# A change to a kernel

A Trainium2 kernel in Tile for eight cores. Each change is traced through the code before it is run; then its result is given, and at the end why.

## The inputs

From the reference program:

~~~python
D_MODEL = 2048
BATCH = 1
SEQ = 256
DEPTH = 1
HEAD_DIM = 128
ATTN_WIDTH = 3 * D_MODEL // 4
N_ATTN_HEADS = ATTN_WIDTH // HEAD_DIM
ATTN_GROUPS = ((128, 1), (512, 4), (2048, 16))
N_GROUPS = len(ATTN_GROUPS)
HEADS_PER_GROUP = N_ATTN_HEADS // N_GROUPS
ATTN_OUT_WIDTH = HEADS_PER_GROUP * HEAD_DIM
BAND = 128
ROPE_THETA = 10000.0
POOL_WIDTH = D_MODEL // 4
POOL_WINDOWS = (2, 4, 8, 16)
POOL_GROUP = POOL_WIDTH // len(POOL_WINDOWS)
IN_WIDTH = 3 * ATTN_WIDTH + POOL_WIDTH + 2 * D_MODEL
PEER_HEADS = 8
PEER_QUERY_DIM = 256
PEER_HALF = PEER_QUERY_DIM // 2
PEER_N_KEYS = 128
PEER_N_EXPERTS = PEER_N_KEYS * PEER_N_KEYS
PEER_TOPK = 16
PEER_CHUNK = 128
EPS = 1e-6
kernel_name = 'hybrid_dilated_pool_peer_block'
_drawn_inputs = setup_float32
def setup_float32(seed: int = 0) -> dict:
    key = jax.random.key(0)
    ks = jax.random.split(key, 17)
    f32 = jnp.float32
    def nrm(k, shape, scale):
        return jax.random.normal(k, shape, f32) * scale
    n_pool = len(POOL_WINDOWS)
    return {
        'x': nrm(ks[0], (BATCH, SEQ, D_MODEL), 1.0),
        'c': nrm(ks[1], (BATCH, D_MODEL), 1.0),
        'ada_w': nrm(ks[2], (DEPTH, D_MODEL, 6 * D_MODEL), 0.5 * D_MODEL ** -0.5),
        'ada_b': nrm(ks[3], (DEPTH, 6 * D_MODEL), 0.02),
        'norm1_g': 1.0 + nrm(ks[4], (DEPTH, D_MODEL), 0.02),
        'w_in': nrm(ks[5], (DEPTH, D_MODEL, IN_WIDTH), D_MODEL ** -0.5),
        'pool_mix': nrm(ks[6], (DEPTH, n_pool, POOL_GROUP, POOL_GROUP), POOL_GROUP ** -0.5),
        'pool_scale': 1.0 + nrm(ks[7], (DEPTH, POOL_WIDTH), 0.1),
        'w_attn_branch': nrm(ks[8], (DEPTH, ATTN_OUT_WIDTH, D_MODEL), ATTN_OUT_WIDTH ** -0.5),
        'w_pool_branch': nrm(ks[9], (DEPTH, POOL_WIDTH, D_MODEL), POOL_WIDTH ** -0.5),
        'w_out': nrm(ks[10], (DEPTH, D_MODEL, D_MODEL), D_MODEL ** -0.5),
        'norm2_g': 1.0 + nrm(ks[11], (DEPTH, D_MODEL), 0.02),
        'peer_wq': nrm(ks[12], (DEPTH, D_MODEL, PEER_HEADS * PEER_QUERY_DIM), D_MODEL ** -0.5),
        'peer_keys': nrm(ks[13], (DEPTH, PEER_HEADS, 2, PEER_N_KEYS, PEER_HALF), PEER_HALF ** -0.5),
        'peer_down': nrm(ks[14], (DEPTH, PEER_N_EXPERTS, D_MODEL), D_MODEL ** -0.5),
        'peer_up': nrm(ks[15], (DEPTH, PEER_N_EXPERTS, D_MODEL), PEER_HEADS ** -0.5),
        'final_g': 1.0 + nrm(ks[16], (D_MODEL,), 0.02),
    }
def setup_float32(seed=0):
    import zlib
    import numpy as np
    out = dict(_drawn_inputs(seed))
    spreads = {}
    factors = {'ada_b': 3.561, 'norm1_g': 8.0, 'pool_scale': 3.413, 'norm2_g': 26.863, 'final_g': 8.316}
    for name, (base, spread) in spreads.items():
        noise = np.random.default_rng([zlib.crc32(name.encode()), seed]).standard_normal(out[name].shape)
        drawn = base * np.exp(spread * noise) if base else spread * noise
        out[name] = jnp.asarray(drawn.astype(out[name].dtype))
    for name, factor in factors.items():
        out[name] = (out[name] * factor).astype(out[name].dtype)
    return out
def setup_inputs():
    return {k: jnp.asarray(v).astype(jnp.bfloat16) for k, v in setup_float32(0).items()}
~~~

## The kernel

This version passes the check below.

~~~python
import numpy as np
from concourse import mybir, bass
F16 = mybir.dt.float16
F32 = mybir.dt.float32
BF = mybir.dt.bfloat16
U32 = mybir.dt.uint32
U16 = mybir.dt.uint16
A = mybir.AluOpType
AF = mybir.ActivationFunctionType
G = [list(range(8))]
EPS = 1e-6
AX = mybir.AxisListType
def input_shard_spec():
    m = ("core_a", "core_b", "hbm")
    return {
        "x": (None, m, None),
        "w_attn_branch": (None, None, m),
        "w_pool_branch": (None, None, m),
        "w_out": (None, m, None),
        "peer_wq": (None, None, m),
        "peer_keys": (None, m, None, None, None),
        "peer_down": (None, m, None),
        "peer_up": (None, m, None),
    }
def _tables():
    inv = 10000.0 ** (-np.arange(64, dtype=np.float64) / 64)
    ang = np.arange(256)[None, :] * inv[:, None]
    cos = np.concatenate([np.cos(ang)] * 2, 0) - 1.0
    sin = np.concatenate([-np.sin(ang), np.sin(ang)], 0)
    rope = np.concatenate([cos, sin], 1).astype(np.float16)
    per = np.zeros((8, 128, 132), np.float32)
    for c in range(8):
        t = np.arange(32 * c, 32 * c + 32)
        per[c, :, 0:128] = np.stack([1.0 / np.minimum(t + 1, w) for w in (2, 4, 8, 16)]).reshape(1, 128)
        per[c, :, 128] = c < 4
        per[c, :, 129] = c >= 4
        per[c, :, 130] = c < 6
        per[c, :, 131] = 32 * c + np.arange(128) % 32
    m16 = np.zeros((3, 8, 128), np.float16)
    for r in range(8):
        m16[0, r, r::8] = 1
        m16[1 + r % 2, r, (r // 2) * 32:(r // 2) * 32 + 32] = 1
    return rope, per.reshape(1024, 132), m16.transpose(1, 0, 2).reshape(8, 384).copy()
def _d(name, ap):
    pass
def kernel(tc, ins, outs):
    nc = tc.nc
    rope_t, per_t, m16_t = (nc.inline_tensor(a, name=n) for a, n in zip(_tables(), ("rope_tab", "per_tab", "m16_tab")))
    pid = nc.sync.partition_id()
    out = outs[0]
    class Block:
        def __init__(self, dsts):
            self.cm = tc.collective(replica_groups=G, shared_outs=dsts, sems=len(dsts))
            self.cc = self.cm.__enter__()
            self.n = 0
            self.open = {}
        def send(self, key, dst, src, **pat):
            sem = self.cc.sems[self.n]
            self.n += 1
            self.open[key] = (sem, self.cc.remote_dma_broadcast_einops(dst, src, remote_sem=sem, **pat), dst)
        def recv(self, key):
            sem, inc, dst = self.open.pop(key)
            self.cc.wait_inc(sem, inc, acquire=[dst])
        def close(self):
            self.cm.__exit__(None, None, None)
    AG = dict(repeat="R p f -> S p R f")
    A2A = dict(rearrange="R p S f -> S p R f")
    RS = dict(rearrange="R (S t) f -> S (R t) f")
    MD = dict(repeat="R h (p b) -> S (R h p) b", sizes=dict(b=16))
    M8 = dict(repeat="R h f -> S R (h f)")
    with tc.manual_schedule(), tc.sbuf_pool(name="sb", bufs=1) as pool, tc.psum_pool(name="ps", bufs=1) as pp, \
            tc.sbuf_pool(name="wts", bufs=1) as wp:
        early = tc.sbuf_pool(name="early", bufs=1)
        ep = early.__enter__()
        def T(shape, dt, name, **k):
            return pool.tile(shape, dt, name=name, **k)
        def E(shape, dt, name, **k):
            return ep.tile(shape, dt, name=name, **k)
        def L(shape, dt, name, **k):
            return lp.tile(shape, dt, name=name, **k)
        def WT(name, kb, off):
            return wp.tile([128, kb * 512], BF, name=name, offset=off * 1024)
        def mm_ps(name="mm", dt=F32):
            return pp.tile([128, 512 if dt == F32 else 1024], dt, name=name, tag="mm", bufs=5)
        def sm_ps(name="sm", dt=F32):
            return pp.tile([128, 512 if dt == F32 else 1024], dt, name=name, tag="sm", bufs=3)
        sync_info = mybir.DependencyInfo(mybir.DependencyClass.Sync, mybir.DependencyReason.DATA)
        window = []
        LIMIT = 1 << 20
        pending, small = [], []
        def ld(out, in_, **kw):
            pending.append((out, in_, kw))
        def pump(n=None, after=None, limit=LIMIT):
            for _ in range(len(pending) if n is None else n):
                out, in_, kw = pending.pop(0)
                inst = nc.sync.dma_start(out=out, in_=in_, **kw).ins
                if after is not None:
                    tc.add_manual_dep(inst, after.ins.name, sync_info, reason="keep the DMA queue short for an exchange")
                    after = None
                size = max((4 if out.dtype == F32 else 2) * int(np.prod(out.shape)), 1 << 15)
                tot = size
                for prev, b in reversed(window):
                    tot += b
                    if tot > limit:
                        tc.add_manual_dep(inst, prev.name, sync_info, reason="bounded DMA backlog")
                        break
                window.append((inst, size))
                if small and len(window) % 2:
                    out, in_, kw = small.pop(0)
                    nc.sync.dma_start(out=out, in_=in_, **kw)
        XT = E([128, 8, 512], F16, "XT", tag="XT")
        xn = wp.tile([128, 16, 256], F16, name="xn", offset=72 * 1024)
        KV = wp.tile([128, 8, 768], F16, name="KV", offset=80 * 1024)
        QD = E([128, 8, 94], F16, "QD")
        md1 = E([128, 2, 16], F32, "md1")
        B1 = Block([XT[:], md1[:, 0, :], md1[:, 1, :], KV[:, :, 0:256], KV[:, :, 256:512], KV[:, :, 512:768], QD[:]])
        ct = E([128, 16], BF, "ct")
        nc.scalar.dma_start(out=ct[:], in_=ins["c"][0, :].rearrange("(p k) -> p k", k=16))
        xo = T([128, 512], BF, "xo")
        nc.scalar.dma_start(out=xo[:], in_=ins["x"][0].rearrange("t (a f) -> a t f", a=4))
        dns = {}
        def dn_load(l2):
            if l2 % 4 == 3:
                dn = wp.tile([128, 8, 512], BF, name=f"dn{l2}", offset=32 * 1024)
            else:
                dn = T([128, 8, 512], BF, "dn", tag="dn", bufs=3)
            n = 4 if l2 == 0 else 8
            for e in range(0, 8, n):
                for q in range(4):
                    ld(dn[q * 32:(q + 1) * 32, e:e + n, :],
                       ins["peer_down"][0, l2 * 256 + e * 32:l2 * 256 + (e + n) * 32, q * 512:(q + 1) * 512].rearrange("(E j) f -> j E f", E=n))
            dns[l2] = dn
        dn_load(0)
        dn0 = pending[-8:]
        del pending[-8:]
        adaw = ins["ada_w"][0].rearrange("(p k) (m n) -> p k m n", k=16, m=6)
        def ld_ada(view, mi, m):
            for kk in range(0, 16, 4):
                ld(view[:, kk:kk + 4, mi, :], adaw[:, kk:kk + 4, m, bass.ds(pid * 256, 256)])
        ada1 = WT("w_ada1", 16, 0)[:].rearrange("p (k m n) -> p k m n", k=16, m=2)
        ld_ada(ada1, 0, 0)
        ld_ada(ada1, 1, 1)
        rpt = E([128, 512], F16, "rpt", tag="rpt")
        ld(rpt[:], rope_t[:, :])
        per = E([128, 132], F32, "per")
        ld(per[:], per_t[bass.ds(pid * 128, 128), :])
        RDEN, FK, FV, FQ, QPOS = per[:, 0:128], per[:, 128:129], per[:, 129:130], per[:, 130:131], per[:, 131:132]
        n1g = E([128, 16], BF, "n1g")
        ld(n1g[:], ins["norm1_g"][0, :].rearrange("(p k) -> p k", k=16))
        adb = E([128, 2, 2, 16], BF, "adb")
        for m in range(2):
            ld(adb[:, m], ins["ada_b"][0, m * 6144:m * 6144 + 4096].rearrange("(m p k) -> p m k", m=2, k=16))
        win = ins["w_in"][0].rearrange("(p k) n -> p k n", k=16)
        wkv = WT("w_kv", 12, 16)[:].rearrange("p (k n) -> p k n", k=16)
        for kk in range(0, 16, 4):
            ld(wkv[:, kk:kk + 4, :], win[:, kk:kk + 4, bass.ds(pid * 384 + 1536, 384)])
        wqp = WT("w_qp", 8, 28)[:].rearrange("p (k n) -> p k n", k=16)
        for kk in range(0, 16, 4):
            ld(wqp[:, kk:kk + 4, :], win[:, kk:kk + 4, bass.ds(pid * 256 + ((pid + 2) >> 3) * 3072, 256)])
        n2g = E([128, 16], BF, "n2g")
        ld(n2g[:], ins["norm2_g"][0, :].rearrange("(p k) -> p k", k=16))
        pmix = E([128, 4, 128], BF, "pmix")
        ld(pmix[:], ins["pool_mix"][0].rearrange("g c d -> c g d"))
        psc = E([128, 4], BF, "psc")
        ld(psc[:], ins["pool_scale"][0].rearrange("(g p) -> p g", p=128), allow_slow_non_contiguous=True)
        m16 = T([8, 384], F16, "m16")
        ld(m16[:], m16_t[:, :])
        SELM, SELA = m16[:, 0:128], (m16[:, 128:256], m16[:, 256:384])
        adb8 = T([8, 2, 256], BF, "adb8")
        for m in range(2):
            ld(adb8[:, m, :], ins["ada_b"][0, 4096 + m * 6144:6144 + m * 6144].rearrange("(r f) -> r f", r=8))
        fg = T([8, 256], BF, "fg")
        ld(fg[:], ins["final_g"].rearrange("(r f) -> r f", r=8))
        kt = T([128, 2, 128], BF, "kt")
        ld(kt[:], ins["peer_keys"][0, 0].rearrange("n k d -> k n d"))
        later = pending[-8:]
        del pending[-8:]
        wg = WT("w_g", 16, 36)[:].rearrange("p (k m n) -> p k m n", k=16, m=2)
        for m in range(2):
            for kk in range(0, 16, 4):
                ld(wg[:, kk:kk + 4, m, :], win[:, kk:kk + 4, bass.ds(pid * 256 + 5120 + m * 2048, 256)])
        wbr = WT("w_br", 4, 52)
        wab = wbr[:, 0:1024].rearrange("p (j n) -> p j n", j=4)
        wpb = wbr[:, 1024:2048].rearrange("p (j n) -> p j n", j=4)
        ld(wab, ins["w_attn_branch"][0].rearrange("(j p) n -> p j n", p=128))
        ld(wpb, ins["w_pool_branch"][0].rearrange("(j p) n -> p j n", p=128))
        adag1 = WT("w_ada_g1", 8, 64)[:].rearrange("p (k m n) -> p k m n", k=16, m=1)
        ld_ada(adag1, 0, 2)
        wo = WT("w_out", 8, 16)[:].rearrange("p (h n) -> p h n", h=2)
        g1 = pending[-4:]
        del pending[-4:]
        for x in range(2):
            for h in range(2):
                ld(wo[:, h, x * 1024:(x + 1) * 1024].rearrange("p (a f) -> p a f", a=4),
                   ins["w_out"][0, h * 128:(h + 1) * 128, :].rearrange("p (a x f) -> p x a f", a=4, x=2)[:, x])
        pending += g1
        ada2 = WT("w_ada2", 16, 0)[:].rearrange("p (k m n) -> p k m n", k=16, m=2)
        ld_ada(ada2, 0, 3)
        ld_ada(ada2, 1, 4)
        wq = WT("w_q", 8, 56)[:].rearrange("p (k n) -> p k n", k=16)
        wqs = ins["peer_wq"][0].rearrange("(p k) n -> p k n", k=16)
        for kk in range(0, 16, 4):
            ld(wq[:, kk:kk + 4, :], wqs[:, kk:kk + 4, :])
        pending += dn0
        dn_load(1)
        pump(8 + 5, limit=1 << 23)
        NH = T([128, 2], F32, "NH")
        nc.gpsimd.memset(NH[:], -0.5)
        I32 = mybir.dt.int32
        pi = T([128, 4], I32, "pi")
        nc.gpsimd.iota(pi[:], [[0, 4]], base=0, channel_multiplier=1)
        jf = E([128, 128], F32, "jf", tag="jf")
        nc.gpsimd.iota(jf[:], [[1, 128]], base=0, channel_multiplier=0, allow_small_or_imprecise_dtypes=True)
        j31 = E([128, 128], F32, "j31")
        nc.gpsimd.iota(j31[:], [[0, 4], [1, 32]], base=0, channel_multiplier=0, allow_small_or_imprecise_dtypes=True)
        j8 = E([128, 128], F32, "j8")
        nc.gpsimd.iota(j8[:], [[1, 16], [0, 8]], base=0, channel_multiplier=0, allow_small_or_imprecise_dtypes=True)
        nt = E([128, 256], F32, "nt", tag="nt")
        nc.gpsimd.iota(nt[:], [[-1, 256]], base=0, channel_multiplier=0, allow_small_or_imprecise_dtypes=True)
        IOC = T([128, 16, 16], F16, "IOC")
        nc.gpsimd.iota(IOC[:], [[1, 16], [0, 16]], base=0, channel_multiplier=0, allow_small_or_imprecise_dtypes=True)
        KEYI = T([128, 2, 128], I32, "KEYI")
        nc.gpsimd.iota(KEYI[:], [[0, 2], [1, 128]], base=0, channel_multiplier=0)
        qps = E([128, 8, 2, 47], F16, "qps")
        nc.gpsimd.memset(qps[:, 0, :, 0:15], 0.0)
        SELT = T([128, 8, 128], F16, "SELT")
        nc.gpsimd.memset(SELT[:], 0.0)
        nc.vector.tensor_scalar(out=pi[:, 1:2], in0=pi[:, 0:1], scalar1=31, scalar2=None, op0=A.bitwise_and)
        nc.vector.tensor_scalar(out=pi[:, 2:3], in0=pi[:, 0:1], scalar1=15, scalar2=None, op0=A.bitwise_and)
        nc.vector.tensor_scalar(out=pi[:, 3:4], in0=pi[:, 0:1], scalar1=3, scalar2=None, op0=A.logical_shift_right)
        pf = T([128, 4], F32, "pf")
        nc.vector.tensor_copy(pf[:], pi[:])
        IDF = T([128, 128], F32, "IDF")
        nc.vector.tensor_scalar(out=IDF[:], in0=jf[:], scalar1=pf[:, 0:1], scalar2=None, op0=A.is_equal)
        B4 = T([128, 128], F32, "B4")
        nc.vector.tensor_scalar(out=B4[:], in0=j31[:], scalar1=pf[:, 1:2], scalar2=1.0 / 2048, op0=A.is_equal, op1=A.mult)
        B8 = T([128, 128], F32, "B8")
        nc.vector.tensor_scalar(out=B8[:], in0=j8[:], scalar1=pf[:, 3:4], scalar2=1.0 / 2048, op0=A.is_equal, op1=A.mult)
        IDT = T([128, 128], F16, "IDT")
        nc.vector.tensor_copy(IDT[:], IDF[:])
        ID = IDT[:]
        IDB = T([128, 128], BF, "IDB")
        nc.vector.tensor_copy(IDB[:], IDF[:])
        SL = T([128, 2, 32], F16, "SL")
        nc.vector.tensor_scalar(out=SL[:, 0, :], in0=jf[:, 0:32], scalar1=pf[:, 2:3], scalar2=None, op0=A.is_equal)
        nc.vector.tensor_scalar(out=SL[:, 1, :], in0=nt[:, 0:32], scalar1=-1.0, scalar2=-16.0, op0=A.mult, op1=A.add)
        nc.vector.tensor_scalar(out=SL[:, 1, :], in0=SL[:, 1, :], scalar1=pf[:, 2:3], scalar2=None, op0=A.is_equal)
        SEL = (SL[:, 0, :], SL[:, 1, :])
        for g in range(8):
            nc.vector.tensor_scalar(out=SELT[:, g, g::8], in0=j8[:, g::8], scalar1=pf[:, 2:3], scalar2=None, op0=A.is_equal)
        sl1 = E([128, 16], F32, "sl1")
        nc.scalar.activation(out=sl1[:], in_=ct[:], func=AF.Tanh, scale=0.5)
        sl2 = E([128, 16], F32, "sl2")
        nc.vector.scalar_tensor_tensor(out=sl2[:], in0=sl1[:], scalar=1.0, in1=ct[:], op0=A.add, op1=A.mult)
        sil = T([128, 16], F16, "sil")
        nc.vector.tensor_scalar(out=sil[:], in0=sl2[:], scalar1=0.5, scalar2=None, op0=A.mult)
        def rstd(src_ap, bmat, nm, pl):
            n = src_ap.shape[1]
            ps = sm_ps("ps_" + nm)
            for x in range(n):
                nc.tensor.matmul(ps[:, 0:1], bmat, src_ap[:, x:x + 1], start=x == 0, stop=x == n - 1)
            r = pl([128, 1], F32, nm)
            r0 = pl([128, 1], F32, nm + "0")
            nc.vector.tensor_scalar(out=r0[:], in0=ps[:, 0:1], scalar1=EPS, scalar2=None, op0=A.add)
            nc.gpsimd.tensor_tensor(out=r[:], in0=r0[:], in1=NH[:, 0:1], op=A.pow)
            return r
        junk = T([128, 512], F32, "junk", tag="junk")
        sq = E([128, 1], F32, "sq")
        nc.scalar.activation(out=junk[:], in_=xo[:], func=AF.Square, accum_out=sq[:])
        rs = rstd(sq[:], B4[:], "rs", E)
        xh = E([128, 512], F16, "xh", tag="xh")
        nc.vector.tensor_scalar(out=xh[:].rearrange("p (b i) -> p i b", b=16), in0=xo[:].rearrange("p (i b) -> p i b", b=16),
                                scalar1=rs[:], scalar2=None, op0=A.mult)
        xT = E([128, 512], F16, "xT")
        nc.vector.transpose(xT[:], xh[:])
        B1.send("x", XT[:], xT[:], **AG)
        def mod_rows(view, nm, pl, ms=(0,), copy=nc.scalar.copy, send=None, mid=lambda: None):
            ps, pr = sm_ps("pm_" + nm), sm_ps("pr_" + nm)
            for m in ms:
                for x in range(2 * m, 2 * m + 2):
                    for k in range(16):
                        nc.tensor.matmul(ps[:, x:x + 1], view[:, k, m, (x % 2) * 128:(x % 2) * 128 + 128], sil[:, k:k + 1],
                                         start=k == 0, stop=k == 15)
                col = pl([128, 2], F32, f"mc{nm}{m}")
                copy(col[:], ps[:, 2 * m:2 * m + 2])
                mid()
                nc.tensor.matmul(pr[0:2, m * 128:m * 128 + 128], col[:], IDF[:], start=True, stop=True)
                row = pl([2, 128], F32, f"mr{nm}{m}", tag=f"mr{m}", bufs=2)
                last = copy(row[:], pr[0:2, m * 128:m * 128 + 128])
                send(m, row)
            return last
        def warm_up(n):
            ps = mm_ps("warm")
            for _ in range(n):
                nc.tensor.matmul(ps[:], SELT[:, 0, :], SELT[:, 0:4, :].rearrange("p a b -> p (a b)"), start=True, stop=True)
        def mod_finish(md, ab, g, nm):
            b = T([128, 16], F32, "b" + nm)
            nc.vector.tensor_tensor(out=b[:], in0=md[:, 0, :], in1=ab[:, 0, :], op=A.add)
            s0 = E([128, 16], F32, "s0" + nm)
            nc.vector.tensor_tensor(out=s0[:], in0=md[:, 1, :], in1=ab[:, 1, :], op=A.add)
            s = T([128, 16], F32, "s" + nm)
            nc.vector.scalar_tensor_tensor(out=s[:], in0=s0[:], scalar=1.0, in1=g, op0=A.add, op1=A.mult)
            return s, b
        send1 = lambda m, row: B1.send(f"m{m}", md1[:, m, :], row[:], **MD)
        mod_rows(ada1, "1", E, (0,), copy=nc.vector.tensor_copy, send=send1)
        warm_up(2)
        cp = mod_rows(ada1, "1b", E, (1,), copy=nc.vector.tensor_copy, send=send1)
        small += later
        pump(4 + 4 + 1, after=cp, limit=1 << 22)
        CS = E([128, 2, 512], F16, "CS", tag="CS")
        for x, f in ((0, FK), (1, FQ)):
            nc.vector.tensor_scalar(out=CS[:, x, 0:256], in0=rpt[:, 0:256], scalar1=f, scalar2=1.0, op0=A.mult, op1=A.add)
            nc.vector.tensor_scalar(out=CS[:, x, 256:512], in0=rpt[:, 256:512], scalar1=f, scalar2=None, op0=A.mult)
        MN = E([128, 2, 128], F16, "MN", tag="jf")
        nc.vector.tensor_scalar(out=MN[:, 0, :], in0=ID, scalar1=FK, scalar2=None, op0=A.mult)
        nc.vector.tensor_scalar(out=MN[:, 1, :], in0=ID, scalar1=FV, scalar2=None, op0=A.mult)
        for k in ("x", "m0", "m1"):
            B1.recv(k)
        s1, b1 = mod_finish(md1, adb[:, 0], n1g[:], "1")
        _d("s1", s1[:])
        def modulate(dst, src, s, b, k):
            o = dst[:, k, :].rearrange("p (r t) -> p r t", t=32)
            i = src[:, :, k * 32:(k + 1) * 32]
            if k in (5, 10, 14):
                nc.gpsimd.tensor_scalar(out=o, in0=i, scalar1=s[:, k:k + 1], scalar2=b[:, k:k + 1], op0=A.mult, op1=A.add)
            elif k % 4 != 3:
                nc.vector.tensor_scalar(out=o, in0=i, scalar1=s[:, k:k + 1], scalar2=b[:, k:k + 1], op0=A.mult, op1=A.add)
            else:
                nc.scalar.activation(out=o, in_=i, func=AF.Identity, scale=s[:, k:k + 1], bias=b[:, k:k + 1])
        warm_up(8)
        for k in range(16):
            modulate(xn, XT, s1, b1, k)
        dq = E([128, 256], F32, "dq", tag="xh")
        nc.vector.tensor_scalar(out=dq[:], in0=nt[:], scalar1=QPOS, scalar2=None, op0=A.add)
        dqi = E([128, 256], I32, "dqi")
        nc.vector.tensor_copy(dqi[:], dq[:])
        ge_ = E([128, 256], F32, "ge_")
        nc.vector.tensor_scalar(out=ge_[:], in0=dq[:], scalar1=0.0, scalar2=None, op0=A.is_ge)
        MASK = E([128, 768], BF, "MASK")
        nc.vector.scalar_tensor_tensor(out=MASK[:, 0:256], in0=dq[:], scalar=128.0, in1=ge_[:], op0=A.is_le, op1=A.mult)
        for x, bits in ((1, 3), (2, 15)):
            dm = E([128, 256], I32, "dm", tag="nt")
            nc.vector.tensor_scalar(out=dm[:], in0=dqi[:], scalar1=bits, scalar2=None, op0=A.bitwise_and)
            nc.vector.scalar_tensor_tensor(out=MASK[:, x * 256:(x + 1) * 256], in0=dm[:], scalar=0.0, in1=ge_[:], op0=A.is_equal, op1=A.mult)
        nc.vector.tensor_scalar(out=MASK[:], in0=MASK[:], scalar1=-1.0, scalar2=1e30, op0=A.add, op1=A.mult)
        _d("xn", xn[:])
        def rope(ps, tab, outv, shape=None):
            cos, sin = CS[:, tab, 0:256], CS[:, tab, 256:512]
            a = E([128, 256], F16, "ra", tag="ra", bufs=2)
            b = E([128, 256], F16, "rb", tag="rb", bufs=2)
            nc.vector.tensor_tensor(out=a[:], in0=ps[:, 0:256], in1=cos, op=A.mult)
            nc.vector.tensor_tensor(out=b[0:64, :], in0=ps[64:128, 0:256], in1=sin[0:64, :], op=A.mult)
            nc.vector.tensor_tensor(out=b[64:128, :], in0=ps[0:64, 0:256], in1=sin[64:128, :], op=A.mult)
            av, bv = a[:], b[:]
            if shape:
                av, bv = av.rearrange(shape[0], **shape[1]), bv.rearrange(shape[0], **shape[1])
            nc.vector.tensor_tensor(out=outv, in0=av, in1=bv, op=A.add)
        def proj(w, c0, name):
            ps = mm_ps(name)
            for k in range(16):
                nc.tensor.matmul(ps[:, 0:256], w[:, k, c0:c0 + 128], xn[:, k, :], start=k == 0, stop=k == 15)
            return ps
        tg = E([128, 2, 512], F16, "tg")
        gps = {}
        def gate(m, h, ks=range(16)):
            if ks[0] == 0:
                gps[m, h] = mm_ps(f"g{m}{h}")
            ps = gps[m, h]
            for k in ks:
                nc.tensor.matmul(ps[:, 0:256], wg[:, k, m, h * 128:(h + 1) * 128], xn[:, k, :], start=k == 0, stop=k == 15)
            if ks[-1] == 15:
                nc.scalar.activation(out=tg[:, h, m * 256:(m + 1) * 256], in_=ps[:, 0:256], func=AF.Tanh, scale=0.5)
        kvs = E([128, 768], F16, "kvs")
        def kv_finish(ps, t):
            tr = E([128, 256], F16, "tr", tag="tr", bufs=2)
            rope(ps, 0, tr[:])
            return tr
        def kv_blend(tr, t):
            pv = sm_ps("pv")
            for h in range(2):
                hs = slice(h * 128, h * 128 + 128)
                nc.tensor.matmul(pv[:, hs], MN[:, 0, :], tr[:, hs], start=True, stop=False)
                nc.tensor.matmul(pv[:, hs], tr[:, hs], MN[:, 1, :], start=False, stop=True)
            cp = nc.scalar.copy(kvs[:, t * 256:(t + 1) * 256], pv[:, 0:256])
            B1.send(f"kv{t}", KV[:, :, t * 256:(t + 1) * 256], kvs[:, t * 256:(t + 1) * 256], **AG)
            return cp
        ps0, ps1 = mm_ps("kv0"), mm_ps("kv1")
        for k in range(16):
            for c, ps in enumerate((ps0, ps1)):
                nc.tensor.matmul(ps[:, 0:256], wkv[:, k, c * 128:c * 128 + 128], xn[:, k, :], start=k == 0, stop=k == 15)
        tr0 = kv_finish(ps0, 0)
        ps2 = proj(wkv, 256, "kv2")
        pump(1, after=kv_blend(tr0, 0))
        tr1 = kv_finish(ps1, 1)
        psq0 = proj(wqp, 0, "q0")
        tr2 = kv_finish(ps2, 2)
        pump(1, after=kv_blend(tr1, 1))
        kv_blend(tr2, 2)
        rope(psq0, 1, qps[:, :, 0, 15:47], ("p (s u) -> p s u", dict(s=8)))
        psq1 = proj(wqp, 128, "q1")
        rope(psq1, 1, qps[:, :, 1, 15:47], ("p (s u) -> p s u", dict(s=8)))
        cp = nc.vector.tensor_copy(qps[:, 1:8, :, 0:15], qps[:, 0:7, :, 32:47])
        B1.send("qd", QD[:], qps[:].rearrange("p s i u -> p s (i u)"), **A2A)
        pump(5 + 2, after=cp)
        gate(0, 0, range(12))
        gate(0, 1, range(8))
        for k in ("kv0", "kv1", "kv2", "qd"):
            B1.recv(k)
        B1.close()
        YA = wp.tile([128, 8, 256], F16, name="YA", offset=32 * 1024)
        rta = E([128, 2, 2, 1024], F16, "rta", tag="XT")
        X2r = E([128, 8, 512], F16, "X2r")
        M8a = T([8, 256], F32, "M8a")
        md2 = E([128, 2, 16], F32, "md2")
        B2 = Block([YA[:], M8a[:], md2[:, 0, :], md2[:, 1, :], rta[:, 0], rta[:, 1], X2r[:]])
        QD4 = QD[:].rearrange("p r (i u) -> p r i u", i=2)
        _d("KV", KV[:])
        _d("QD", QD[:])
        DTO = (80, 40, 64, 0)
        DTS = {}
        DT = []
        def dt_step(l):
            if l % 4 == 0 and l // 4 not in DTS:
                DTS[l // 4] = WT(f"dt{l // 4}", 16, DTO[l // 4])
            dn = dns[l // 2]
            src = dn[:, (l % 2) * 4:(l % 2) * 4 + 4, :].rearrange("p E f -> p (E f)").bitcast(F32).rearrange("p (E s b) -> p b E s", E=4, s=32)
            dst = DTS[l // 4][:, (l % 4) * 2048:(l % 4 + 1) * 2048]
            nc.vector.transpose(dst.bitcast(F32).rearrange("p (b E j) -> p b E j", b=8, E=4), src)
            DT.append(dst.rearrange("p (b j r) -> p b r j", b=8, j=128))
        UP = []
        def up_load(dc):
            v = WT(f"up{dc}", 16, (16, 80, 40, 64)[dc])[:].rearrange("p (l f) -> p l f", l=16)
            for l in range(0, 16, 2):
                ld(v[:, l:l + 2, :], ins["peer_up"][0].rearrange("(l p) d -> p l d", p=128)[:, l:l + 2, dc * 512:(dc + 1) * 512])
            UP.append(v)
        sA, sB = sm_ps("sA"), sm_ps("sB")
        for g in range(3):
            s = (sA, sA, sB)[g]
            for j in range(4):
                hh = 4 * g + j
                nc.tensor.matmul(s[32 * j:32 * j + 32, (g % 2) * 256:(g % 2) * 256 + 256],
                                 QD4[:, hh // 2, hh % 2, 15:47], KV[:, hh // 3, (hh % 3) * 256:(hh % 3) * 256 + 256],
                                 start=True, stop=True)
        pin = QD4[:, 6:8, :, :].rearrange("p r i u -> p (r i) u")
        cur = pin
        W = E([128, 4, 32], F32, "pW")
        for st in range(4):
            nx = E([128, 4, 47], F32, f"pw{st}", tag="pw", bufs=2)
            sh = 1 << st
            nc.gpsimd.tensor_tensor(out=nx[:, st:4, 2 * sh - 1:47], in0=cur[:, st:4, 2 * sh - 1:47], in1=cur[:, st:4, sh - 1:47 - sh], op=A.add)
            nc.gpsimd.tensor_tensor(out=W[:, st, :], in0=nx[:, st, 15:47], in1=RDEN[:, st * 32:(st + 1) * 32], op=A.mult)
            cur = nx[:]
        dp = E([128, 4, 32], F16, "dp")
        nc.gpsimd.tensor_tensor(out=dp[:], in0=W[:], in1=pin[:, :, 15:47], op=A.subtract)
        smk = E([128, 768], F32, "smk", tag="smk")
        mx = E([128, 2], F32, "mx")
        nc.vector.tensor_tensor_reduce(out=smk[:, 0:512], in0=sA[:], in1=MASK[:, 0:512], scale=1.0, scalar=-3e38, op0=A.add, op1=A.max, accum_out=mx[:, 0:1])
        nc.vector.tensor_tensor_reduce(out=smk[:, 512:768], in0=sB[:, 0:256], in1=MASK[:, 512:768], scale=1.0, scalar=mx[:, 0:1], op0=A.add, op1=A.max, accum_out=mx[:, 1:2])
        sc_ = 128.0 ** -0.5
        nb = E([128, 1], F32, "nb")
        nc.vector.tensor_scalar(out=nb[:], in0=mx[:, 1:2], scalar1=-sc_, scalar2=None, op0=A.mult)
        P = E([128, 768], F16, "P", tag="P")
        den = E([128, 1], F32, "den")
        nc.scalar.activation(out=P[:], in_=smk[:], func=AF.Exp, scale=sc_, bias=nb[:], accum_out=den[:])
        rd = E([128, 1], F32, "rd")
        nc.vector.reciprocal(rd[:], den[:])
        Pn = E([128, 768], F16, "Pn", tag="Pn")
        nc.vector.tensor_scalar(out=Pn[:], in0=P[:], scalar1=rd[:], scalar2=None, op0=A.mult)
        gate(0, 0, range(12, 16))
        gate(0, 1, range(8, 16))
        gate(1, 0, range(8))
        pP = sm_ps("pP")
        for g in range(4):
            nc.tensor.matmul(pP[:, g * 32:(g + 1) * 32], pmix[:, g, :], dp[:, g, :], start=True, stop=True)
        pT = sm_ps("pT", F16)
        for x in range(6):
            nc.tensor.transpose(pT[:, x * 128:(x + 1) * 128], Pn[:, x * 128:(x + 1) * 128], ID)
        Y = E([128, 256], F16, "Y")
        nc.vector.tensor_tensor(out=Y[:, 128:256].rearrange("p (g t) -> p g t", g=4), in0=pP[:, 0:128].rearrange("p (g t) -> p g t", g=4),
                                in1=psc[:].unsqueeze(2).to_broadcast([128, 4, 32]), op=A.mult)
        PT = E([128, 6, 128], F16, "PT")
        nc.scalar.copy(PT[:, 0:2].rearrange("p x q -> p (x q)"), pT[:, 0:256])
        nc.vector.tensor_copy(PT[:, 2:6].rearrange("p x q -> p (x q)"), pT[:, 256:768])
        gate(1, 0, range(8, 16))
        pY = sm_ps("pY")
        for j in range(4):
            for g in range(3):
                hh = 4 * g + j
                for h in range(2):
                    nc.tensor.matmul(pY[:, j * 32:(j + 1) * 32], KV[:, 4 + hh // 3, (hh % 3) * 256 + h * 128:(hh % 3) * 256 + h * 128 + 128],
                                     PT[:, g * 2 + h, j * 32:(j + 1) * 32], start=(g == 0 and h == 0), stop=(g == 2 and h == 1))
        cp = nc.vector.tensor_copy(Y[:, 0:128], pY[:, 0:128])
        B2.send("y", YA[:], Y[:], **AG)
        pump(4 + 4 + 1, after=cp)
        gate(1, 1)
        def branches():
            B2.recv("y")
            _d("YA", YA[:])
            for h in range(2):
                ps = mm_ps("ps_ab")
                for m, w in ((0, wab), (1, wpb)):
                    for j in range(4):
                        nc.tensor.matmul(ps[:, m * 256:(m + 1) * 256], w[:, j, h * 128:(h + 1) * 128],
                                         YA[:, :, m * 128 + j * 32:m * 128 + j * 32 + 32], start=j == 0, stop=j == 3)
                mt = E([128, 512], F16, "mt", tag="mt", bufs=2)
                for m in range(2):
                    ms = slice(m * 256, m * 256 + 256)
                    nc.vector.scalar_tensor_tensor(out=mt[:, ms], in0=tg[:, h, ms], scalar=1.0, in1=ps[:, ms], op0=A.add, op1=A.mult)
                nc.vector.tensor_tensor(out=mg[:, h, :].rearrange("p (i r t) -> p r i t", i=2, r=8), in0=mt[:, 0:256].rearrange("p (r i t) -> p r i t", r=8, i=2),
                                        in1=mt[:, 256:512].rearrange("p (r i t) -> p r i t", r=8, i=2), op=A.add)
            _d("mg", mg[:])
        mg = E([128, 2, 256], F16, "mg", tag="rpt")
        branches()
        adh = T([8, 256], F32, "adh", tag="mg1")
        nc.vector.tensor_scalar(out=adh[:], in0=adb8[:, 0, :], scalar1=0.5, scalar2=None, op0=A.mult)
        poa = wp.tile([128, 2, 2, 1024], F16, name="poa", offset=24 * 1024)
        def w_out(x):
            for i in range(2):
                for c in range(2):
                    ps = mm_ps("ps_wo")
                    for h in range(2):
                        nc.tensor.matmul(ps[:], mg[:, h, i * 128:(i + 1) * 128], wo[:, h, x * 1024 + c * 512:x * 1024 + c * 512 + 512],
                                         start=h == 0, stop=h == 1)
                    if c:
                        cp = nc.vector.tensor_copy(poa[:, x, i, c * 512:(c + 1) * 512], ps[:])
                    else:
                        nc.scalar.copy(poa[:, x, i, c * 512:(c + 1) * 512], ps[:])
            if x == 0:
                pump(1, after=cp)
            B2.send(f"r{x}", rta[:, x], poa[:, x], rearrange="R (S t) i f -> S (R t) i f")
        w_out(0)
        w_out(1)
        mod_rows(adag1, "g1", E, send=lambda m, row: B2.send("g1", M8a[:], row[:], **M8))
        B2.recv("g1")
        mh1 = E([8, 256], F16, "mh1")
        cp = nc.vector.scalar_tensor_tensor(out=mh1[:], in0=M8a[:], scalar=0.5, in1=adh[:], op0=A.mult, op1=A.add)
        pump(6 + 2, after=cp)
        pb = sm_ps("pb")
        for q in range(2):
            nc.tensor.matmul(pb[:, q * 256:(q + 1) * 256], SELA[q], mh1[:], start=True, stop=True)
        FG = T([128, 256], F32, "FG")
        pf_ = sm_ps("pf")
        nc.tensor.matmul(pf_[:, 0:256], SELM, fg[:], start=True, stop=True)
        nc.scalar.copy(FG[:], pf_[:, 0:256])
        g1b = E([128, 512], F32, "g1b", tag="CS")
        nc.scalar.copy(g1b[:], pb[:])
        send2 = lambda m, row: B2.send(f"m{m}", md2[:, m, :], row[:], **MD)
        hl = T([128, 512], F32, "hl")
        ht = E([128, 512], F32, "ht", tag="smk")
        sq2 = E([128, 2], F32, "sq2")
        for x in range(2):
            pU = mm_ps("pU")
            cols = slice(x * 256, x * 256 + 256)
            B2.recv(f"r{x}")
            for i in range(2):
                for a in range(4):
                    nc.tensor.matmul(pU[32 * a:32 * a + 32, 0:256], SEL[i], rta[:, x, i, a * 256:(a + 1) * 256], start=i == 0, stop=i == 1)
            nc.vector.tensor_tensor(out=ht[:, cols], in0=pU[:, 0:256], in1=g1b[:, cols], op=A.mult)
            nc.vector.tensor_tensor(out=hl[:, cols], in0=ht[:, cols], in1=xo[:, cols], op=A.add)
            nc.scalar.activation(out=junk[:, cols], in_=hl[:, cols], func=AF.Square, accum_out=sq2[:, x:x + 1])
        _d("hl", hl[:])
        rs2 = rstd(sq2[:], B4[:], "rs2", E)
        mod_rows(ada2, "2", E, (0,), send=send2)
        mod_rows(ada2, "2b", E, (1,), send=send2)
        x2p = E([128, 512], F16, "x2p", tag="P")
        nc.vector.tensor_scalar(out=x2p[:].rearrange("p (b i) -> p i b", b=16), in0=hl[:].rearrange("p (i b) -> p i b", b=16),
                                scalar1=rs2[:], scalar2=None, op0=A.mult)
        x2T = E([128, 512], F16, "x2T", tag="Pn")
        cp = nc.vector.transpose(x2T[:], x2p[:])
        B2.send("x2", X2r[:], x2T[:], **AG)
        hl2 = T([128, 2, 256], F32, "hl2")
        pump(after=cp)
        for a in range(4):
            for e in range(2):
                for i in range(2):
                    small.append((hl2[2 * a + e::8, i, :], hl[a * 32 + i * 16:a * 32 + i * 16 + 16, e * 256:(e + 1) * 256], {}))
        dn_load(2)
        dn_load(3)
        warm_up(12)
        B2.recv("m0")
        B2.recv("m1")
        s2, b2 = mod_finish(md2, adb[:, 1], n2g[:], "2")
        X2 = T([128, 16, 256], F16, "X2")
        B2.recv("x2")
        B2.close()
        for k in range(16):
            modulate(X2, X2r, s2, b2, k)
        dt_step(0)
        early.__exit__(None, None, None)
        late = tc.sbuf_pool(name="late", bufs=1, reuse_waits="tile")
        lp = late.__enter__()
        adag2 = WT("w_ada_g2", 8, 56)[:].rearrange("p (k m n) -> p k m n", k=16, m=1)
        pump()
        pk = sm_ps("pk", F16)
        pkb = pk[:].bitcast(BF)
        IB = L([128, 128, 32], F16, "IB", tag="IB")
        nc.gpsimd.iota(IB[:], [[1, 128], [0, 32]], base=0, channel_multiplier=0, allow_small_or_imprecise_dtypes=True)
        RD = L([128, 3, 32], F16, "RD")
        GT = L([128, 8, 512], F16, "GT")
        M8b = T([8, 256], F32, "M8b", tag="mg1")
        B3 = Block([RD[:], GT[:], M8b[:]])
        RECT, NC_ = ((0, 0, 2, 16), (32, 2, 6, 5), (62, 8, 8, 1)), 70
        POS = L([128, NC_], I32, "POS")
        for c, a, na, nb_ in RECT:
            nc.gpsimd.iota(POS[:, c:c + na * nb_], [[16, na], [1, nb_]], base=16 * a, channel_multiplier=0)
        keysT = L([128, 2, 128], BF, "keysT")
        for n in range(2):
            nc.tensor.transpose(pkb[:, n * 128:(n + 1) * 128], kt[:, n, :], IDB[:])
        nc.scalar.copy(keysT[:].rearrange("p n k -> p (n k)"), pkb[:, 0:256])
        qT = L([128, 2, 256], F16, "qT")
        pq = [mm_ps("ps_q"), mm_ps("ps_q")]
        for k in range(16):
            for n in range(2):
                nc.tensor.matmul(pq[n][:, 0:256], wq[:, k, n * 128:(n + 1) * 128], X2[:, k, :], start=k == 0, stop=k == 15)
        nc.scalar.copy(qT[:, 0, :], pq[0][:, 0:256])
        nc.vector.tensor_copy(qT[:, 1, :], pq[1][:, 0:256])
        sc = L([128, 2, 2, 128], F32, "sc", tag="sc")
        for u in range(2):
            ps = sm_ps("ps_s")
            for n in range(2):
                nc.tensor.matmul(ps[:, n * 128:(n + 1) * 128], qT[:, n, u * 128:(u + 1) * 128], keysT[:, n, :], start=True, stop=True)
            nc.vector.scalar_tensor_tensor(out=sc[:, u, :, :].rearrange("p n k -> p (n k)").bitcast(I32), in0=ps[:, 0:256].bitcast(I32), scalar=-128,
                                           in1=KEYI[:].rearrange("p n k -> p (n k)"), op0=A.bitwise_and, op1=A.bitwise_or)
        dt_step(1)
        dn_load(4)
        pump()
        HG = L([128, 16, 256], F16, "HG")
        def down(l):
            dt = DT[l]
            ps = mm_ps("ps_dn")
            for k in range(16):
                nc.tensor.matmul(ps[:, 0:256], dt[:, k // 2, k % 2, :], X2[:, k, :], start=k == 0, stop=k == 15)
            nc.scalar.activation(out=HG[:, l, :].rearrange("p (i r t) -> p r i t", i=2, r=8),
                                 in_=ps[:, 0:256].rearrange("p (r i t) -> p r i t", i=2, r=8), func=AF.Gelu)
        G2B = wp.tile([128, 2048], F16, name="G2B", offset=56 * 1024)
        g2d = nc.dram_tensor("gate2_row", [2048], F16)
        def gate2():
            mh2 = wp.tile([8, 256], F16, name="mh2", offset=61 * 1024)
            nc.gpsimd.tensor_tensor(out=mh2[:], in0=M8b[:], in1=adb8[:, 1, :], op=A.add)
            st = nc.sync.dma_start(out=g2d[:].rearrange("(r f) -> r f", r=8), in_=mh2[:])
            pump(4)
            bcast = nc.sync.dma_start(out=G2B[:], in_=g2d[:].unsqueeze(0).to_broadcast([128, 2048]))
            tc.add_manual_dep(bcast.ins, st.ins.name, sync_info, reason="the row is read back from DRAM")
        tv = L([128, 2, 2, 16], F32, "tv")
        cv = L([128, 2, 16], F32, "cv")
        sc2 = L([128, 2, 2, 128], F32, "sc2", tag="sc2")
        cd = L([128, 2, NC_], F32, "cd", tag="sc")
        cd2 = L([128, 2, NC_], F32, "cd2", tag="sc2")
        W1 = L([128, 128, 32], F16, "W1", tag="W1")
        O2 = L([128, 128, 32], F16, "O2", tag="O2")
        un = [(u, n) for u in range(2) for n in range(2)]
        for u, n in un:
            nc.vector.max(out=tv[:, u, n, 0:8], in_=sc[:, u, n, :])
        down(0)
        down(1)
        for u, n in un:
            nc.vector.match_replace(out=sc2[:, u, n, :], in_to_replace=tv[:, u, n, 0:8], in_values=sc[:, u, n, :], imm_value=-3e38)
        dt_step(2)
        for u, n in un:
            nc.vector.max(out=tv[:, u, n, 8:16], in_=sc2[:, u, n, :])
        down(2)
        dt_step(3)
        for c, a, na, nb_ in RECT:
            for u in range(2):
                nc.vector.tensor_tensor(out=cd[:, u, c:c + na * nb_].rearrange("p (a b) -> p a b", a=na),
                                        in0=tv[:, u, 0, a:a + na].unsqueeze(2).to_broadcast([128, na, nb_]),
                                        in1=tv[:, u, 1, 0:nb_].unsqueeze(1).to_broadcast([128, na, nb_]), op=A.add)
        nc.vector.scalar_tensor_tensor(out=cd[:].bitcast(I32), in0=cd[:].bitcast(I32), scalar=-256,
                                       in1=POS[:].unsqueeze(1).to_broadcast([128, 2, NC_]), op0=A.bitwise_and, op1=A.bitwise_or)
        down(3)
        ld_ada(adag2, 0, 5)
        dn_load(5)
        up_load(0)
        pump(4 + 4 + 3)
        for u in range(2):
            nc.vector.max(out=cv[:, u, 0:8], in_=cd[:, u])
        for u in range(2):
            nc.vector.match_replace(out=cd2[:, u], in_to_replace=cv[:, u, 0:8], in_values=cd[:, u], imm_value=-3e38)
        dt_step(4)
        down(4)
        for u in range(2):
            nc.vector.max(out=cv[:, u, 8:16], in_=cd2[:, u])
        ge = L([128, 2, 16], F32, "ge")
        nc.vector.tensor_tensor(out=ge[:], in0=cv[:], in1=cv[:, :, 0:1].to_broadcast([128, 2, 16]), op=A.subtract)
        nc.scalar.activation(out=ge[:], in_=ge[:], func=AF.Exp)
        dt_step(5)
        down(5)
        R3 = L([128, 2, 3, 16], F16, "R3")
        hi = L([128, 2, 2, 16], I32, "hi")
        nc.vector.tensor_scalar(out=hi[:, 0], in0=cv[:].bitcast(I32), scalar1=4, scalar2=15, op0=A.logical_shift_right, op1=A.bitwise_and)
        nc.vector.tensor_scalar(out=hi[:, 1], in0=cv[:].bitcast(I32), scalar1=15, scalar2=None, op0=A.bitwise_and)
        ti = L([128, 2, 2, 16], I32, "ti")
        nc.vector.tensor_scalar(out=ti[:], in0=tv[:].bitcast(I32), scalar1=127, scalar2=None, op0=A.bitwise_and)
        hf = L([128, 2, 2, 16], F16, "hf")
        nc.vector.tensor_copy(hf[:], hi[:])
        tf = L([128, 2, 2, 16], F16, "tf")
        nc.vector.tensor_copy(tf[:], ti[:])
        eqs = [L([128, 2, 16, 16], F16, f"eq{n}") for n in range(2)]
        for n in (0, 1):
            for u in range(2):
                nc.vector.tensor_tensor(out=eqs[n][:, u], in0=hf[:, n, u, :].unsqueeze(1).to_broadcast([128, 16, 16]),
                                        in1=IOC[:], op=A.is_equal)
        for n in (0, 1):
            for u in range(2):
                (nc.vector if n else nc.gpsimd).tensor_tensor(out=eqs[n][:, u], in0=eqs[n][:, u], in1=tf[:, u, n, :].unsqueeze(2).to_broadcast([128, 16, 16]), op=A.mult)
        gd = L([128, 2], F32, "gd")
        dt_step(6)
        mod_rows(adag2, "g2", L, send=lambda m, row: B3.send("g2", M8b[:], row[:], **M8), mid=lambda: down(6))
        ix = L([128, 2, 2, 16], F32, "ix")
        for n in (1, 0):
            nc.vector.tensor_reduce(out=ix[:, n], in_=eqs[n][:].rearrange("p u a k -> p u k a"), axis=AX.X, op=A.add)
        nc.vector.tensor_reduce(out=gd[:], in_=ge[:], axis=AX.X, op=A.add)
        gr = L([128, 2], F32, "gr")
        nc.vector.reciprocal(gr[:], gd[:])
        nc.vector.tensor_copy(R3[:, :, 0:2, :].rearrange("p u n k -> p n u k"), ix[:])
        nc.vector.tensor_tensor(out=R3[:, :, 2, :], in0=ge[:], in1=gr[:].unsqueeze(2).to_broadcast([128, 2, 16]), op=A.mult)
        dt_step(7)
        RTt = L([16, 3, 256], F16, "RTt", tag="sc")
        for u in range(2):
            pr = sm_ps("pr", F16)
            for m in range(3):
                nc.tensor.transpose(pr[0:16, m * 128:(m + 1) * 128], R3[:, u, m, :], ID)
            cp = nc.vector.tensor_copy(RTt[:, :, u * 128:(u + 1) * 128], pr[0:16, 0:384].rearrange("p (m t) -> p m t", m=3))
        B3.send("rd", RD[:], RTt[:], rearrange="R k m (S t) -> S (R k) m t")
        dn_load(6)
        dn_load(7)
        first = pending[-8:]
        pending[:] = first + pending[:-8]
        pump(4, after=cp)
        B3.recv("rd")
        _d("RD", RD[:])
        dt_step(8)
        up_load(1)
        TS = ((0, 8), (8, 16), (16, 24), (24, 32))
        def bc(m, t0, t1):
            return RD[:, m, t0:t1].unsqueeze(1).to_broadcast([128, 128, t1 - t0])
        Gs = L([128, 8, 512], F16, "Gs", tag="Gs")
        Gv = Gs[:].rearrange("p S (l t) -> p (S l) t", l=16)
        down(7)
        down(8)
        B3.recv("g2")
        gate2()
        pump()
        for c, (t0, t1) in enumerate(TS):
            w, o, ib = W1[:, :, t0:t1], O2[:, :, t0:t1], IB[:, :, t0:t1]
            nc.vector.tensor_tensor(out=w, in0=ib, in1=bc(0, t0, t1), op=A.is_equal)
            nc.vector.tensor_tensor(out=o, in0=ib, in1=bc(1, t0, t1), op=A.is_equal)
            nc.vector.tensor_tensor(out=w, in0=w, in1=bc(2, t0, t1), op=A.mult)
            dt_step(9 + c)
            for tq in range(t0 // 4, t1 // 4):
                ps = sm_ps("ps_G")
                for a in range(4):
                    nc.tensor.matmul(ps[:, a * 128:(a + 1) * 128], O2[:, :, tq * 4 + a], W1[:, :, tq * 4 + a], start=True, stop=True)
                cp = nc.scalar.copy(Gv[:, :, tq * 4:tq * 4 + 4].rearrange("p x t -> p t x"), ps[:].rearrange("p (t x) -> p t x", t=4))
            if c < 3:
                down(9 + c)
        B3.send("gt", GT[:], Gs[:], **A2A)
        up_load(2)
        up_load(3)
        pump(after=cp)
        for l in range(13, 16):
            dt_step(l)
        for l in range(12, 16):
            down(l)
        B3.recv("gt")
        B3.close()
        GTv = GT[:].rearrange("p r (l i t) -> p l i r t", l=16, i=2)
        ORR = L([128, 8, 512], F16, "ORR", tag="W1")
        OAs = L([128, 2, 8, 256], BF, "OAs", tag="O2")
        B4b = Block([ORR[:, x, :] for x in range(7)] + [ORR[:, 7, 0:256], ORR[:, 7, 256:512]] + [OAs[:, x] for x in range(2)])
        GTv = GT[:].rearrange("p r (l i t) -> p l i r t", l=16, i=2)
        for l in range(16):
            hv = HG[:, l, :].rearrange("p (i r t) -> p i r t", i=2, r=8)
            (nc.gpsimd if l % 5 == 3 else nc.vector).tensor_tensor(out=hv, in0=hv, in1=GTv[:, l], op=A.mult)
        _d("AA", HG[:])
        opb = L([128, 8, 512], F16, "opb", tag="IB")
        hs = L([128, 2, 2, 256], F16, "hs", tag="sc2")
        nc.gpsimd.tensor_copy(hs[:, 0], hl2[:])
        nc.gpsimd.tensor_tensor(out=hs[:, 1], in0=hl2[:], in1=hs[:, 0], op=A.subtract)
        pO = [None, None]
        def up_chunk(i, dc):
            ps = mm_ps("ps_up")
            n = 256 if i * 4 + dc == 7 else 512
            for c in range(0, 512, n):
                for l in range(16):
                    nc.tensor.matmul(ps[:, c:c + n], HG[:, l, i * 128:(i + 1) * 128], UP[dc][:, l, c:c + n], start=l == 0, stop=l == 15)
                nc.vector.tensor_tensor(out=opb[:, i * 4 + dc, c:c + n], in0=ps[:, c:c + n], in1=G2B[:, dc * 512 + c:dc * 512 + c + n], op=A.mult)
                B4b.send((i, dc, c), ORR[:, i * 4 + dc, c:c + n], opb[:, i * 4 + dc, c:c + n], **RS)
        def reduce(i, dc):
            if dc == 0:
                pO[i] = sm_ps("pO")
                for z in range(2):
                    nc.tensor.matmul(pO[i][:, 0:256], ID, hs[:, z, i, :], start=z == 0, stop=False)
            for e in range(2):
                if (i, dc, e * 256) in B4b.open:
                    B4b.recv((i, dc, e * 256))
                nc.tensor.matmul(pO[i][:, 0:256], SELT[:, 2 * dc + e, :], ORR[:, i * 4 + dc, e * 256:(e + 1) * 256],
                                 start=False, stop=dc == 3 and e == 1)
        def finish(i):
            y = pO[i][:, 0:256]
            y2 = L([128, 256], F32, "y2", tag="sc")
            sq3 = L([128, 1], F32, f"sq3{i}")
            nc.scalar.activation(out=y2[:], in_=y, func=AF.Square, accum_out=sq3[:])
            rs3 = rstd(sq3[:], B8[:], f"rs3{i}", L)
            ob = L([128, 256], BF, "ob", tag="ob", bufs=2)
            nc.vector.scalar_tensor_tensor(out=ob[:], in0=y, scalar=rs3[:], in1=FG[:], op0=A.mult, op1=A.mult)
            OA = OAs[:, i]
            B4b.send(f"f{i}", OA, ob[:], **AG)
            B4b.recv(f"f{i}")
            nc.sync.dma_start(out=out[0].rearrange("(r i t) (g f) -> i (t g) r f", r=8, i=2, g=8)[i], in_=OA)
        for i in range(2):
            for dc in range(4):
                up_chunk(i, dc)
                if dc:
                    reduce(i, dc - 1)
                elif i:
                    reduce(0, 3)
                    finish(0)
        reduce(1, 3)
        finish(1)
        B4b.close()
        late.__exit__(None, None, None)
~~~

## The check

Each version is built for the chip and then run in the instruction-level simulator with its race detector on. The run must end, and the outputs must be finite and agree with the reference within bounds. A version can fail by a data race, a semaphore race, a deadlock, NaN or inf, wrong values, a read of memory that it has not written, or a refusal by the build. The simulator fills memory that was never written with NaN and refuses most reads of bytes that still belong to an earlier tile. Tile gives a tile its slot at its first write; tiles of one tag take their slots in the order in which the code first writes them, while other ready work may be reordered; a deadlock over slots is found when the kernel is built.

## Change 1, to the kernel above

~~~diff
--- before.py
+++ after.py
@@ -402,7 +402,7 @@
         cp = nc.vector.tensor_copy(qps[:, 1:8, :, 0:15], qps[:, 0:7, :, 32:47])
         B1.send("qd", QD[:], qps[:].rearrange("p s i u -> p s (i u)"), **A2A)
         pump(5 + 2, after=cp)
-        gate(0, 0, range(12))
+        gate(0, 0, range(8))
         gate(0, 1, range(8))
         for k in ("kv0", "kv1", "kv2", "qd"):
             B1.recv(k)
@@ -466,7 +466,7 @@
         nc.vector.reciprocal(rd[:], den[:])
         Pn = E([128, 768], F16, "Pn", tag="Pn")
         nc.vector.tensor_scalar(out=Pn[:], in0=P[:], scalar1=rd[:], scalar2=None, op0=A.mult)
-        gate(0, 0, range(12, 16))
+        gate(0, 0, range(8, 16))
         gate(0, 1, range(8, 16))
         gate(1, 0, range(8))
         pP = sm_ps("pP")
@@ -530,20 +530,14 @@
             B2.send(f"r{x}", rta[:, x], poa[:, x], rearrange="R (S t) i f -> S (R t) i f")
         w_out(0)
         w_out(1)
-        mod_rows(adag1, "g1", E, send=lambda m, row: B2.send("g1", M8a[:], row[:], **M8))
+        cp = mod_rows(adag1, "g1", E, send=lambda m, row: B2.send("g1", M8a[:], row[:], **M8))
+        pump(6 + 2, after=cp)
         B2.recv("g1")
         mh1 = E([8, 256], F16, "mh1")
         cp = nc.vector.scalar_tensor_tensor(out=mh1[:], in0=M8a[:], scalar=0.5, in1=adh[:], op0=A.mult, op1=A.add)
-        pump(6 + 2, after=cp)
         pb = sm_ps("pb")
         for q in range(2):
             nc.tensor.matmul(pb[:, q * 256:(q + 1) * 256], SELA[q], mh1[:], start=True, stop=True)
-        FG = T([128, 256], F32, "FG")
-        pf_ = sm_ps("pf")
-        nc.tensor.matmul(pf_[:, 0:256], SELM, fg[:], start=True, stop=True)
-        nc.scalar.copy(FG[:], pf_[:, 0:256])
-        g1b = E([128, 512], F32, "g1b", tag="CS")
-        nc.scalar.copy(g1b[:], pb[:])
         send2 = lambda m, row: B2.send(f"m{m}", md2[:, m, :], row[:], **MD)
         hl = T([128, 512], F32, "hl")
         ht = E([128, 512], F32, "ht", tag="smk")
@@ -555,19 +549,22 @@
             for i in range(2):
                 for a in range(4):
                     nc.tensor.matmul(pU[32 * a:32 * a + 32, 0:256], SEL[i], rta[:, x, i, a * 256:(a + 1) * 256], start=i == 0, stop=i == 1)
-            nc.vector.tensor_tensor(out=ht[:, cols], in0=pU[:, 0:256], in1=g1b[:, cols], op=A.mult)
+            nc.vector.tensor_tensor(out=ht[:, cols], in0=pU[:, 0:256], in1=pb[:, cols], op=A.mult)
             nc.vector.tensor_tensor(out=hl[:, cols], in0=ht[:, cols], in1=xo[:, cols], op=A.add)
             nc.scalar.activation(out=junk[:, cols], in_=hl[:, cols], func=AF.Square, accum_out=sq2[:, x:x + 1])
-        _d("hl", hl[:])
         rs2 = rstd(sq2[:], B4[:], "rs2", E)
         mod_rows(ada2, "2", E, (0,), send=send2)
-        mod_rows(ada2, "2b", E, (1,), send=send2)
         x2p = E([128, 512], F16, "x2p", tag="P")
         nc.vector.tensor_scalar(out=x2p[:].rearrange("p (b i) -> p i b", b=16), in0=hl[:].rearrange("p (i b) -> p i b", b=16),
                                 scalar1=rs2[:], scalar2=None, op0=A.mult)
         x2T = E([128, 512], F16, "x2T", tag="Pn")
         cp = nc.vector.transpose(x2T[:], x2p[:])
         B2.send("x2", X2r[:], x2T[:], **AG)
+        mod_rows(ada2, "2b", E, (1,), send=send2)
+        FG = T([128, 256], F32, "FG")
+        pf_ = sm_ps("pf")
+        nc.tensor.matmul(pf_[:, 0:256], SELM, fg[:], start=True, stop=True)
+        nc.scalar.copy(FG[:], pf_[:, 0:256])
         hl2 = T([128, 2, 256], F32, "hl2")
         pump(after=cp)
         for a in range(4):
~~~

### Trace

1. The diff, hunk by hunk.
 - Before the B1 receives: `gate(0, 0, range(12))` becomes `range(8)`. It touches the "mm" tile `gps[0, 0]` and `wg`.
 - After `Pn`: `range(12, 16)` becomes `range(8, 16)` on the same tile.
 - At g1: `pump(6 + 2)` moves ahead of `B2.recv("g1")`, with `after=` now the row copy. `FG`, `pf_` and `g1b` leave this place, and `g1b` (tag "CS") is gone.
 - In the x loop: `in1=g1b[:, cols]` becomes `in1=pb[:, cols]`, an "sm" PSUM tile. `_d("hl", ...)` goes.
 - Tail: `mod_rows(ada2, "2b", ...)` moves behind the x2 send, and `FG`/`pf_` follow it.

2. Gate split: does the accumulation still cover k 0 to 15 once? The first call makes the tile and runs k=0 (start) to 7; the second runs k=8 to 15 (stop). Nothing else writes that tile in between. `gps[0, 1]` is a separate tile already split at 8. The tanh runs on `ks[-1] == 15`, so only after the second call. Closed.

3. Moved pump: can its loads wait on something that comes after them? `mod_rows` returns `last`, the ScalarE copy of `row`, which is assigned for ms=(0,), so `cp.ins` exists. That copy needs `adag1`, `sil` and PE, not the g1 receive. The loads go to `w_ada2` (0 to 16 KiB, over the finished `w_ada1`), `w_q` (56 to 64 KiB) and the dn tiles that follow; none needs `mh1`. The small list still advances through the same function. No cycle appears.

4. Send order in B2: do semaphores still pair? `send` takes `self.cc.sems[self.n]`. The order was y, r0, r1, g1, m0, m1, x2 (indices 0 to 6) and is now y, r0, r1, g1, m0, x2 (5), m1 (6). Seven destinations give seven semaphores. `recv` looks up by key, and every core runs the same order. Each is sent before its receive: m0, m1 and x2 are all received after `warm_up(12)`. This closes.

5. "sm" slots, three of them. `pm_g1`, `pr_g1` and `pb` take one each. `pb` now lives until the x=1 multiply. The next sm tile is the `rs2` sum, then `pm_2`, `pr_2`, which can take the places of `pm_g1`, `pr_g1`, then `pb`. The `rs2` matmul needs `sq2`, which needs both multiplies on `pb`, and those need only pU ("mm") and `rta`. The release of `pb` therefore depends on nothing behind it. No deadlock over slots.

6. `FG`: who writes it before `finish`? `pf_` is written by the matmul on `SELM` and `fg`, then ScalarE copies it, still within the early phase and before `finish`. `fg` and `m16` come from the small loads, as before. Closed. Dropping `g1b` leaves no reader, since its only use was the edited multiply.

7. The new operand in the multiply: `nc.vector.tensor_tensor(out=ht[:, cols], in0=pU[:, 0:256], in1=pb[:, cols], op=A.mult)`. `pU = mm_ps("pU")` comes from `pp`, the PSUM pool. `pb = sm_ps("pb")` comes from the same pool. Is a VectorE instruction with both tensor inputs in PSUM legal? The Trainium skill's PSUM page says a VectorE instruction may take at most one tensor input from PSUM, and that with two the chip reads the second as zeros without an error. The stated exemptions are pointer scalars and the match-load pairs. `pb[:, cols]` is [128, 256], a tensor, so neither exemption applies.

8. Does the rest of the code respect that rule? `rope` multiplies `ps` by SBUF `CS`; `branches` multiplies `ps[:, ms]` by SBUF `tg`; `finish` takes `y` from PSUM with `FG` in SBUF; `up_chunk` pairs `ps` with `G2B`. The removed `nc.scalar.copy(g1b[:], pb[:])` was what brought the gate row into SBUF. At x=0 columns 0:256 and at x=1 columns 256:512 break the rule, on every schedule.

9. How it shows: a builder that checks operands refuses this instruction. If instead it is let through with the chip's behaviour, `ht` is 0 and `hl` becomes `xo`, so the attention branch drops out, giving finite wrong values. The printed lines do not show which layer checks it.

10. Weighing: gates, pump, semaphores and slots hold. The one certain fault is the two-PSUM-input `tensor_tensor`. The build would meet it first, so a refusal is forecast, with wrong values as second choice; a pass remains possible if neither build nor simulator enforces the rule.

Verdict before the run: the build refuses it (chance of passing: 23 in 100).

### Result

The version was refused by the build.

~~~text
AssertionError: tensor_tensor: in0 and in1 cannot both be in PSUM; an instruction reads at most one non-scalar input from PSUM (copy one to SBUF first)
~~~

## Trying a fix

Step 7 found this fault: in the message, in0 is the slice of `pU` and in1 is `pb[:, cols]`, both PSUM tiles. The repair supplies the gate row from SBUF, so `g1b` and its one ScalarE copy return for both values of x.

~~~diff
--- before.py
+++ after.py
@@ -539,4 +539,6 @@
         for q in range(2):
             nc.tensor.matmul(pb[:, q * 256:(q + 1) * 256], SELA[q], mh1[:], start=True, stop=True)
+        g1b = E([128, 512], F32, "g1b", tag="CS")
+        nc.scalar.copy(g1b[:], pb[:])
         send2 = lambda m, row: B2.send(f"m{m}", md2[:, m, :], row[:], **MD)
         hl = T([128, 512], F32, "hl")
@@ -550,5 +552,5 @@
                 for a in range(4):
                     nc.tensor.matmul(pU[32 * a:32 * a + 32, 0:256], SEL[i], rta[:, x, i, a * 256:(a + 1) * 256], start=i == 0, stop=i == 1)
-            nc.vector.tensor_tensor(out=ht[:, cols], in0=pU[:, 0:256], in1=pb[:, cols], op=A.mult)
+            nc.vector.tensor_tensor(out=ht[:, cols], in0=pU[:, 0:256], in1=g1b[:, cols], op=A.mult)
             nc.vector.tensor_tensor(out=hl[:, cols], in0=ht[:, cols], in1=xo[:, cols], op=A.add)
             nc.scalar.activation(out=junk[:, cols], in_=hl[:, cols], func=AF.Square, accum_out=sq2[:, x:x + 1])
~~~

The multiply again reads one PSUM tile and one SBUF tile. `g1b` needs 2 KiB per partition, exactly what the finished `CS` tile holds, and `pb` is released after the copy. The refusal may have hidden a fault in the moved pump, the x2 send ahead of m1 or the later `FG`; recounted, their tiles, semaphores and waits form no cycle. A pass is likely. Chance of passing: 90 in 100.

The patched version passed the check.

The run confirms that the multiply with `in1=g1b[:, cols]` is accepted and that nothing in the rest of the change fails the check; the patched version was not run on a chip. The patch cures the fault. It gives up only the part of the change that dropped `g1b`. Copying `pU[:, 0:256]` to SBUF for each x would also leave one PSUM input. No run tested the moved pump, the send order or the later `FG` alone.

## Why change 1 failed

The rule that decides is on the Trainium skill's PSUM page: a VectorE instruction may take at most one tensor input from PSUM, and a per-partition pointer scalar does not count. Before the change, `nc.scalar.copy(g1b[:], pb[:])` protected the multiply. It put the gate row in a tile of the SBUF pool `early`, so only the other input was in PSUM.

On a chip. The build refuses this version, so no program exists and nothing reaches a chip.

The trace in hindsight. The forecast of a refusal was right, by the real cause. Step 7 decided it, and step 8 named the removed copy that had protected the line.

One detail of step 3 is false: the moved `pump(6 + 2)` issues eight loads, the last six of `w_ada2` and the first two of `w_q`; the first dn loads, those of l2 = 0 and 1, are issued only by the later `pump(after=cp)`. Its finding of no cycle does not rest on that.

Step 9 left open whether the builder checks the operands; the result settles that it does. Steps 2 to 6 cleared the gate split, the pump, the send order, the slots and `FG`; the patched version keeps those edits and passed, which agrees with them. Step 5's slot account had `pb` living until the multiply at x=1; the patch ends its use at the ScalarE copy, so that longer life was not run.

To carry over. When a change removes a copy from PSUM to SBUF and feeds the PSUM tile straight to a two-input VectorE instruction, look up which memory the other tensor input is in: at most one may be PSUM.
